# A change to a kernel

A Trainium2 kernel in Tile. Each change is traced through the code before it is run; then its result is given, and at the end why.

## The inputs

From the reference program:

~~~python
D_MODEL = 1024
BATCH = 1
SEQ = 1024
DEPTH = 1
DEC_BATCH = 8
DEC_SEQ = 4
PAST_LEN = 8192
PAGE_SIZE = 128
D_LRU = D_MODEL // 2
LRU_BLOCKS = 8
LRU_BW = D_LRU // LRU_BLOCKS
CONV_W = 4
LRU_C = 8.0
D_RWKV = D_MODEL - D_LRU
RWKV_HEAD = 64
RWKV_HEADS = D_RWKV // RWKV_HEAD
R_DECAY = 64
R_ICLR = 64
R_GATE = 128
D_MIX = D_LRU + D_RWKV
RWKV_PROJ_W = 3 * D_RWKV + R_DECAY + R_ICLR + R_GATE
IN_W = 2 * D_LRU + RWKV_PROJ_W
D_FF = 256 * ((8 * D_MODEL // 3 + 255) // 256)
N_MOD = 9
NORM_EPS = 1e-6
GN_EPS = 64e-5
L2_EPS = 1e-12
kernel_name = "hybrid_rglru_rwkv7_adaln_step"
~~~

The reference program's inputs, by name, type and shape:

~~~text
x_prompt: float32 [1, 1024, 1024]
x_sample: float32 [8, 4, 1024]
c_prompt: float32 [1, 1024]
c_sample: float32 [8, 1024]
state_lru_conv: float32 [1, 8, 3, 512]
state_lru_h: float32 [1, 8, 512]
state_rwkv_shift: float32 [1, 8, 1792]
state_rwkv_wkv: float32 [1, 8, 8, 64, 64]
w_ada: float32 [1, 1024, 9216]
b_ada: float32 [1, 9216]
ffn1_norm: float32 [1, 1024]
ffn1_w_gate: float32 [1, 1024, 2816]
ffn1_w_up: float32 [1, 1024, 2816]
ffn1_w_down: float32 [1, 2816, 1024]
mix_norm: float32 [1, 1024]
w_in: float32 [1, 1024, 2816]
w_out: float32 [1, 1024, 1024]
lru_conv_w: float32 [1, 4, 512]
lru_conv_b: float32 [1, 512]
lru_wx: float32 [1, 8, 64, 64]
lru_bx: float32 [1, 512]
lru_wa: float32 [1, 8, 64, 64]
lru_ba: float32 [1, 512]
lru_lambda: float32 [1, 512]
rwkv_mu: float32 [1, 1792]
rwkv_w0: float32 [1, 512]
rwkv_w2: float32 [1, 64, 512]
rwkv_a0: float32 [1, 512]
rwkv_a2: float32 [1, 64, 512]
rwkv_g2: float32 [1, 128, 512]
rwkv_k_k: float32 [1, 512]
rwkv_k_a: float32 [1, 512]
rwkv_r_k: float32 [1, 8, 64]
rwkv_ln_w: float32 [1, 512]
rwkv_ln_b: float32 [1, 512]
ffn2_norm: float32 [1, 1024]
ffn2_w_gate: float32 [1, 1024, 2816]
ffn2_w_up: float32 [1, 1024, 2816]
ffn2_w_down: float32 [1, 2816, 1024]
final_norm: float32 [1024]
~~~

## The kernel

This version passes the check below. Parts that the changes do not touch are left out, as marked.

~~~python
import numpy as np
from contextlib import ExitStack, contextmanager
import concourse.bass as bass
import concourse.tile as tile
from concourse import mybir
F32 = mybir.dt.float32
F32R = mybir.dt.float32r
AF = mybir.ActivationFunctionType
ALU = mybir.AluOpType
PSUM = bass.MemoryType.PSUM
D, NP, NB, TS = 1024, 1024, 8, 4
T = NP + NB * TS
KD = D // 128
DFF = 2816
NH = DFF // 128
CH = [(0, 384), (384, 384), (768, 288)]
PL = NP - 768
NORM_EPS = 1e-6
GROUPS = [(0, 3), (3, 4)] + [(g, g + 3) for g in range(4, 22, 3)]
DL = 0.6065306597126334
CL = 64
NC = NP // CL
GN_EPS = 64e-5
L2_EPS = 1e-12
V_N1, V_NM, V_N2, V_NF = 72, 80, 88, 96
V_CW, V_CB, V_BX, V_BA, V_LAM = 104, 120, 124, 128, 132
V_MU, V_W0, V_A0, V_KK, V_KA, V_RK, V_LNW, V_LNB = 136, 150, 154, 158, 162, 166, 170, 174
def trunk(tc, a):
    nc = tc.nc
    es = ExitStack()
    const = es.enter_context(tc.tile_pool(name="const", bufs=1, reuse_waits="tile"))
    PL_, m = {}, {}
    def split(raw, hi, lo):
        nc.scalar.activation(hi, raw, AF.Copy)
        nc.vector.tensor_tensor(lo, raw, hi.bitcast(F32), op=ALU.subtract)
    def weight(src):
        r = PL_["w"].tile([128, 1024], F32, "wr", "wr")
        nc.sync.dma_start(r if len(src.shape) == 2 else r.rearrange("p (k o) -> p k o", k=src.shape[1]), src)
        h = PL_["w"].tile([128, 1024], F32R, "wh", "wh")
        l = PL_["w"].tile([128, 1024], F32R, "wl", "wl")
        split(r, h, l)
        return h, l
    def mm3(ps, parts):
        n = len(parts)
        for i, (wh, wl, xh, xl) in enumerate(parts):
            nc.tensor.matmul(ps, wh, xl, start=(i == 0), stop=False)
            nc.tensor.matmul(ps, wl, xh, start=False, stop=False)
            nc.tensor.matmul(ps, wh, xh, start=False, stop=(i == n - 1))
    class Pool:
        def __init__(self, pool, bufs):
            self.pool, self.bufs = pool, bufs
        def tile(self, shape, dt, tag, name):
            return self.pool.tile(shape, dt, tag=tag, name=name, bufs=self.bufs[tag])
    def opened(ph, name, bufs, **kw):
        return Pool(ph.enter_context(tc.tile_pool(name=name, bufs=1, **kw, reuse_waits="tile")), bufs)
    P = opened(es, "ps", {"mm": 3, "q": 2, "wu": 2, "py": 1}, space=PSUM)
    fn = [0]
    def F(shape, name):
        fn[0] += 1
        return P.tile(shape, F32, tag=("mm", "q", "wu", "mm", "q", "wu", "mm")[fn[0] % 7], name=name)
    def MM(shape, name):
        return P.tile(shape, F32, tag="mm", name=name)
    def PY(shape, name):
        return P.tile(shape, F32, tag="py", name=name)
    vec = const.tile([128, 178], F32, name="vec")
    nc.sync.dma_start(vec, a["vec"])
    cT = const.tile([128, KD, 32], F32, name="cT")
    nc.vector.memset(cT, 0.0)
    ctr = const.tile([128, KD, 9], F32, name="ctr")
    nc.sync.dma_start(ctr, a["cT"])
    nc.scalar.activation(cT[:, :, 0:9], ctr, AF.Silu)
    ones = const.tile([128, 1], F32, name="ones")
    nc.vector.memset(ones, 1.0 / D)
    ident = const.tile([128, 128], F32, name="ident")
    from concourse.masks import make_identity
    make_identity(nc, ident)
    eps = const.tile([128, 1], F32, name="eps")
    nc.vector.memset(eps, NORM_EPS)
    hp = es.enter_context(tc.tile_pool(name="hp", bufs=1, reuse_waits="tile"))
    PL_["mc"] = es.enter_context(tc.tile_pool(name="mc", bufs=1, side="right", reuse_waits="tile"))
    mod = const.tile([128, 72, 9], F32, name="mod")
    E = const.tile([128, 9], F32, name="E")
    nc.vector.tensor_tensor(E, ident[:, 0:9], ident[:, 32:41], op=ALU.add)
    nc.vector.tensor_tensor(E, E, ident[:, 64:73], op=ALU.add)
    nc.vector.tensor_tensor(E, E, ident[:, 96:105], op=ALU.add)
    def ada(b, ps_, sp):
        t0, st = (b, KD) if b < KD else (2 * b, 1)
        ps = ps_([128, 256], "adaps")
        for hf in range(2):
            w = PL_["w"].tile([128, 1024], F32, "wr", "wa").rearrange("p (q o) -> p q o", q=4)
            nc.sync.dma_start(w, a["w_ada"][b, hf])
            for q in range(4):
                nc.tensor.matmul(ps[32 * q:32 * q + 32, :], cT[:, 4 * hf + q, :], w[:, q, :],
                                 start=(hf == 0), stop=(hf == 1), tile_position=(0, 32 * q))
            if hf == 0:
                yield
        r = sp.tile([128, 256], F32, tag="adar", name="adar")
        nc.scalar.activation(r, ps, AF.Copy)
        pt = ps_([128, 2, 9], "adat")
        for j in range(2):
            nc.tensor.matmul(pt[:, j, :], r[:, 128 * j:128 * j + 128], E, start=True, stop=True)
        e = t0 + st + 1
        nc.vector.tensor_tensor(mod[:, t0:e:st, :], pt, vec[:, t0:e:st].unsqueeze(2).to_broadcast([128, 2, 9]), op=ALU.add)
        yield
    def coeff(s, i, k, gcol):
        nc.vector.scalar_tensor_tensor(s[:, k, :], mod[:, 8 * i + k, :], 1.0,
                                       vec[:, gcol + k:gcol + k + 1].to_broadcast([128, 9]), op0=ALU.add, op1=ALU.mult)
    def rstd_of(ci, ps_, sp):
        c, n = CH[ci]
        b = n // 4
        acc = sp.tile([128, n], F32, tag="acc", name="nacc")
        for k in range(KD):
            if k == 0:
                nc.scalar.activation(acc, x[:, 0, c:c + n], AF.Square)
            else:
                sq = sp.tile([128, n], F32, tag="sq", name="nsq")
                nc.scalar.activation(sq, x[:, k, c:c + n], AF.Square)
                nc.vector.tensor_tensor(acc, acc, sq, op=ALU.add)
        ps = ps_([b, 4], "nps")
        for s in range(4):
            nc.tensor.matmul(ps[:, s:s + 1], acc[:, b * s:b * s + b], ones, start=(s == 0), stop=(s == 3))
        rn = sp.tile([128, 4], F32, tag="rn", name="rn")
        nc.scalar.activation(rn[0:b], ps, AF.Sqrt, bias=eps[0:b])
        nc.vector.reciprocal(rn[0:b], rn[0:b])
        pb = ps_([128, n], "npb")
        for s in range(4):
            nc.tensor.matmul(pb[:, b * s:b * s + b], rn[0:b, s:s + 1].to_broadcast([b, 128]), ident[0:b, 0:b], start=True, stop=True)
        rs = sp.tile([128, n], F32, tag="rs", name="nrs")
        nc.scalar.activation(rs, pb, AF.Copy)
        return rs
    def norm(k, ci, rs, sc, i_sh, h, sp):
        c, n = CH[ci]
        np_ = n if ci < 2 else PL
        t = sp.tile([128, n], F32, tag="t", name="nt")
        sh = mod[:, 8 * i_sh + k, :]
        nc.vector.scalar_tensor_tensor(t[:, 0:np_], x[:, k, c:c + np_], sc[:, k, 0:1], rs[:, 0:np_],
                                       op0=ALU.mult, op1=ALU.mult)
        hi, lo = h[ci][0][:, k, 0:np_], h[ci][1][:, k, 0:np_]
        nc.scalar.activation(hi, t[:, 0:np_], AF.Identity, bias=sh[:, 0:1])
        nc.vector.scalar_tensor_tensor(lo, t[:, 0:np_], sh[:, 0:1], hi.bitcast(F32), op0=ALU.add, op1=ALU.subtract)
    def norm_samples(rs, sc, i_sh, h, sp):
        t = sp.tile([128, KD, 32], F32, tag="t", name="nts")
        tk = t.rearrange("p k (b s) -> p k b s", b=NB)
        xs = x[:, :, NP:T]
        nc.vector.tensor_tensor(t, xs, rs[:, PL:PL + 32].unsqueeze(1).to_broadcast([128, KD, 32]), op=ALU.mult)
        nc.vector.tensor_tensor(tk, tk, sc[:, :, 1:9].unsqueeze(3).to_broadcast([128, KD, NB, TS]), op=ALU.mult)
        nc.vector.tensor_tensor(tk, tk, mod[:, 8 * i_sh:8 * i_sh + 8, 1:9].unsqueeze(3).to_broadcast([128, KD, NB, TS]), op=ALU.add)
        split(t, h[2][0][:, :, PL:PL + 32], h[2][1][:, :, PL:PL + 32])
    def acc_x(ps, ci, ob, g, gs):
        c, n = CH[ci]
        np_ = n if ci < 2 else PL
        nc.vector.scalar_tensor_tensor(x[:, ob, c:c + np_], ps[:, 0:np_], g[:, ob, 0:1], x[:, ob, c:c + np_],
                                       op0=ALU.mult, op1=ALU.add)
        if np_ < n:
            nc.vector.tensor_tensor(sacc[:, ob, :], ps[:, np_:n], sacc[:, ob, :], op=ALU.add)
    sacc = const.tile([128, KD, 32], F32, name="sacc")
    def add_samples(g):
        sv = sacc.rearrange("p k (b s) -> p k b s", b=NB)
        nc.vector.tensor_tensor(sv, sv, g[:, :, 1:9].unsqueeze(3).to_broadcast([128, KD, NB, TS]), op=ALU.mult)
        nc.vector.tensor_tensor(x[:, :, NP:T], x[:, :, NP:T], sacc, op=ALU.add)
    def ffn(pre, h, gc, sp, hid, done, bg=iter(())):
        nc.vector.memset(sacc, 0.0)
        for g0, g1 in GROUPS:
            ms = list(range(g0, g1))
            hid_t = []
            for m in ms:
                wg = weight(a[pre + "_w_gate"][m])
                next(bg, None)
                wu = weight(a[pre + "_w_up"][m])
                next(bg, None)
                fh = hid.tile([128, T], F32R, tag="fh", name="fh")
                fl = hid.tile([128, T], F32R, tag="fl", name="fl")
                hid_t.append((fh, fl))
                for ci, (c, n) in enumerate(CH):
                    pg = F([128, n], "pg")
                    pu = F([128, n], "pu")
                    for ps, w in ((pg, wg), (pu, wu)):
                        mm3(ps, [(w[0][:, 128 * k:128 * k + 128], w[1][:, 128 * k:128 * k + 128],
                                  h[ci][0][:, k], h[ci][1][:, k]) for k in range(KD)])
                    sg = sp.tile([128, n], F32, tag="t", name="sg")
                    nc.scalar.activation(sg, pg, AF.Silu)
                    hf = sp.tile([128, n], F32, tag="t", name="hf")
                    nc.vector.tensor_tensor(hf, pu, sg, op=ALU.mult)
                    split(hf, fh[:, c:c + n], fl[:, c:c + n])
            wd = []
            for m in ms:
                wd.append(weight(a[pre + "_w_down"][m]))
                next(bg, None)
            last = g1 == NH
            for ci, (c, n) in enumerate(CH):
                for ob in range(KD):
                    ps = F([128, n], "pd")
                    mm3(ps, [(wd[j][0][:, 128 * ob:128 * ob + 128], wd[j][1][:, 128 * ob:128 * ob + 128],
                              hid_t[j][0][:, c:c + n], hid_t[j][1][:, c:c + n]) for j in range(len(ms))])
                    acc_x(ps, ci, ob, gc, None)
                if last and ci == 2:
                    add_samples(gc)
                if last:
                    done(ci)
    dram = es.enter_context(tc.tile_pool(name="dram", bufs=1, space=bass.MemoryType.DRAM))
    RW = 2304
    dC = [dram.tile([NP, RW], F32, name=f"dc{h}") for h in range(2)]
    MN = (256, 0)
    OV = (0, 2048)
    O2, OT, OG = 1024, 1536, 1792
    dKs = dram.tile([2, 2, 32, 2, 192], F32, name="dks")
    dM = dram.tile([4, NC, 128, 64], F32, name="dm")
    dGs = dram.tile([2, 2, 32, 2, 128], F32, name="dgs")
    dAs = dram.tile([128, 4, 2, 32], F32, name="das")
    dBV = dram.tile([2, 64, 2, 2, T], F32, name="dbv")
    dY = dram.tile([4, 128, T], F32, name="dy")
    dT1 = dram.tile([4, NC, 2, 32, 32], F32, name="dt1")
    def rows(h, off, n):
        return dC[h][:, off:off + n].rearrange("(c s) f -> s c f", s=CL)
    def smp(ap, w=TS):
        return ap.rearrange("p (b s) -> p b s", s=w)
    def chk(ap, w=CL):
        return ap.rearrange("p (c s) -> p c s", s=w)
    def mixer_consts():
        m = {}
        g2 = PL_['mc'].tile([128, 512], F32, name="g2w")
        nc.sync.dma_start(g2, a["g2"])
        m["g2"] = g2
        for n, sh in (("cmask", [128, 128]), ("smask", [32, 64]), ("bmask", [128, NB]), ("shiftT", [128, 14, NB]),
                      ("convT", [128, 4, NB, 3]), ("h0T", [128, 4, NB])):
            m[n] = PL_['mc'].tile(sh, F32, name=n)
            nc.sync.dma_start(m[n], a[n])
        bo = PL_['mc'].tile([128, 128], F32, name="bo")
        nc.vector.memset(bo, 0.0)
        nc.vector.memset(bo[0:64, 0:64], 1.0)
        nc.vector.memset(bo[64:128, 64:128], 1.0)
        m["bo"] = bo
        hv = PL_['mc'].tile([128, 178], F32, name="hv")
        nc.vector.tensor_scalar(hv, vec, 0.5, None, op0=ALU.mult)
        m["hv"] = hv
        om = PL_['mc'].tile([128, 14], F32, name="om")
        nc.vector.tensor_scalar(om, vec[:, V_MU:V_MU + 14], -1.0, 1.0, op0=ALU.mult, op1=ALU.add)
        m["om"] = om
        oka = PL_['mc'].tile([128, 4], F32, name="oka")
        nc.vector.tensor_scalar(oka, hv[:, V_KA:V_KA + 4], -1.0, 1.0, op0=ALU.mult, op1=ALU.add)
        m["oka"] = oka
        m["shO"] = PL_['mc'].tile([128, 14, 9], F32, name="shO")
        m["cvO"] = PL_['mc'].tile([128, 4, 9, 3], F32, name="cvO")
        m["hO"] = PL_['mc'].tile([128, 4, 9], F32, name="hO")
        m["pc"] = PL_['mc'].tile([128, NC, 4], F32, name="pc")
        m["pcs"] = PL_['mc'].tile([128, 4, NB], F32, name="pcs")
        e2 = PL_['mc'].tile([128, 1], F32, name="gneps")
        nc.vector.memset(e2, GN_EPS)
        m["gneps"] = e2
        lam = vec[:, V_LAM:V_LAM + 4]
        t = [PL_['mc'].tile([128, 4], F32, name=f"spt{i}") for i in range(5)]
        nc.scalar.activation(t[0], lam, AF.Abs)
        nc.scalar.activation(t[0], t[0], AF.Exp, scale=-1.0)
        nc.vector.tensor_scalar(t[1], t[0], 2.0, None, op0=ALU.add)
        nc.vector.reciprocal(t[1], t[1])
        nc.vector.tensor_tensor(t[1], t[0], t[1], op=ALU.mult)
        nc.vector.tensor_tensor(t[2], t[1], t[1], op=ALU.mult)
        nc.vector.memset(t[3], 1.0 / 21)
        for d in range(19, 0, -2):
            nc.vector.tensor_tensor(t[3], t[3], t[2], op=ALU.mult)
            nc.vector.tensor_scalar(t[3], t[3], 1.0 / d, None, op0=ALU.add)
        nc.vector.tensor_tensor(t[3], t[3], t[1], op=ALU.mult)
        nc.vector.tensor_scalar(t[4], lam, -1.0, 0.0, op0=ALU.mult, op1=ALU.max)
        nc.vector.scalar_tensor_tensor(t[4], t[3], 2.0, t[4], op0=ALU.mult, op1=ALU.add)
        m["sp4"] = PL_['mc'].tile([128, 4], F32, name="sp4")
        m["nsp8"] = PL_['mc'].tile([128, 4], F32, name="nsp8")
        nc.vector.tensor_scalar(m["sp4"], t[4], 4.0, None, op0=ALU.mult)
        nc.vector.tensor_scalar(m["nsp8"], t[4], -8.0, None, op0=ALU.mult)
        m["wg"] = []
        for n in ("lru_wx", "lru_wa"):
            w = PL_['mc'].tile([128, 4, 128], F32, name=n)
            nc.vector.memset(w, 0.0)
            for p in range(2):
                nc.sync.dma_start(w[64 * p:64 * p + 64, :, 64 * p:64 * p + 64],
                                  a[n].rearrange("(f p) i j -> p i f j", p=2)[p])
            m["wg"].append(w)
        return m
    def proj(*tis):
        W = [weight(a["w_in"][ti]) for ti in tis]
        for ci, (c, n) in enumerate(CH):
            for j, w in enumerate(W):
                ps = MM([128, n], "pj") if len(W) == 1 else F([128, n], "pj")
                mm3(ps, [(w[0][:, 128 * k:128 * k + 128], w[1][:, 128 * k:128 * k + 128],
                          h2[ci][0][:, k], h2[ci][1][:, k]) for k in range(KD)])
                yield (ci, c, n, ps) if len(W) == 1 else (j, ci, c, n, ps)
    def evac_pad(R, pad, ps, ci, c, n):
        w = pad + TS
        o_ = pad + NP
        if ci < 2:
            nc.scalar.activation(R[:, pad + c:pad + c + n], ps, AF.Copy)
        else:
            nc.scalar.activation(R[:, pad + c:pad + NP], ps[:, 0:PL], AF.Copy)
            nc.scalar.activation(smp(R[:, o_:o_ + NB * w], w)[:, :, pad:w], smp(ps[:, PL:n]), AF.Copy)
    class Shifted:
        def __init__(self, mi):
            self.mi = mi
            self.xs = S("xs")
        def put(self, ci, c, n, ps):
            mi, xs = self.mi, self.xs
            mu = vec[:, V_MU + mi:V_MU + mi + 1]
            add = lambda o, p: nc.vector.scalar_tensor_tensor(o, p, mu, o, op0=ALU.mult, op1=ALU.add)
            np_ = n if ci < 2 else PL
            nc.scalar.activation(xs[:, c:c + n], ps, AF.Copy, scale=m["om"][:, mi:mi + 1])
            add(xs[:, c + 1:c + np_], ps[:, 0:np_ - 1])
            if ci > 0:
                add(xs[:, c:c + 1], self.edge)
            if ci < 2:
                self.edge = PL_["sm_"].tile([128, 1], F32, tag="edge", name="edge", bufs=4)
                nc.vector.tensor_copy(self.edge, ps[:, n - 1:n])
            else:
                sv, pv = smp(xs[:, NP:T]), smp(ps[:, PL:n])
                add(sv[:, :, 1:4], pv[:, :, 0:3])
# ... lines 313 to 315 left out
        def end(self):
            return self.xs
    def shifted(mi, wi):
        s = Shifted(mi)
        for p in proj(wi):
            s.put(*p)
        return s.end()
    qn = [0]
    def Q(shape, name):
        qn[0] += 1
        return P.tile(shape, F32, tag=("q", "wu")[qn[0] % 2], name=name)
    def gram(src, X, incl, swap):
        for c0 in range(0, NC, 8):
            pg = Q([128, 8, CL], "pgm")
            for c in range(8):
                t0 = CL * (c0 + c)
                for par in range(2):
                    v, o = slice(64 * par, 64 * par + 64), 64 * (par ^ swap)
                    nc.tensor.matmul(pg[o:o + 64, c], src[v, t0:t0 + CL], X[v, t0:t0 + CL], start=True, stop=True,
                                     tile_position=(64 * par, o))
            gm = PL_['sm_'].tile([128, 8, CL], F32, tag="gm", name="gm")
            nc.vector.tensor_tensor(gm, pg, m["cmask"][:, 64 * incl:64 * incl + 64].unsqueeze(1).to_broadcast([128, 8, CL]), op=ALU.mult)
            yield c0, gm
    def state_side(hp_, j, X):
        for h in range(2):
            nc.gpsimd.dma_start(rows(h, MN[h] + 128 * (4 * h + hp_) + 64 * j, CL), chk(X[64 * h:64 * h + 64, 0:NP]))
    def value_side(hp_, j, c0, gm):
        for h in range(2):
            nc.gpsimd.dma_start(rows(h, MN[h] + 128 * (4 * (1 - h) + hp_) + 64 * j, CL)[:, c0:c0 + 8], gm[64 * h:64 * h + 64])
    def prep_k(hp_, wa, k_=None):
        col = lambda t, i: t[:, i + hp_:i + hp_ + 1]
        k_ = shifted(4 + hp_, 12 + hp_) if k_ is None else k_
        th, ta = Lg("th"), S("ta")
        for ci, (c, n) in enumerate(CH):
# ... lines 350 to 367 left out
        rn = PL_['sm_'].tile([128, 9, 2], F32, tag="rn", name="rn")
        for s in range(9):
            n = 128 if s < 8 else 32
            nc.tensor.matmul(st[0:n, s, :], kk[:, 128 * s:128 * s + n], m["bo"][:, 0:128:64], start=True, stop=True)
        for ap in (lambda t: t[:, 0:8, :], lambda t: t[0:32, 8, :]):
            nc.scalar.activation(ap(rn), ap(st), AF.Sqrt)
            nc.vector.tensor_scalar(ap(rn), ap(rn), L2_EPS, None, op0=ALU.max)
            nc.vector.reciprocal(ap(rn), ap(rn))
        for s0 in (0, 4, 8):
            ns = 4 if s0 < 8 else 1
            w = 512 if s0 < 8 else 32
            pb = Q([128, w], "pb")
            for s in range(s0, s0 + ns):
                n = 128 if s < 8 else 32
                for j in range(2):
                    nc.tensor.matmul(pb[64 * j:64 * j + 64, 128 * (s - s0):128 * (s - s0) + n],
# ... lines 384 to 387 left out
        A = S("A")
# ... lines 389 to 396 left out
        D_ = nc.gpsimd.dma_start
# ... lines 398 to 405 left out
    def grams_s(hp_, j, kt, bt, X):
        pg = [Q([32, 2, 32], "pgs") for par in range(2)]
        for kb, src in ((0, kt), (1, bt)):
            for par in range(2):
                v = slice(64 * par, 64 * par + 64)
                nc.tensor.matmul(pg[par][:, kb], src[v, NP:T], X[v, NP:T], start=True, stop=True, tile_position=(64 * par, 0))
        for par in range(2):
            gm = PL_['sm_'].tile([32, 2, 32], F32, tag="gms", name="gms")
            nc.vector.tensor_tensor(gm, pg[par], m["smask"][:, 32 * j:32 * j + 32].unsqueeze(1).to_broadcast([32, 2, 32]), op=ALU.mult)
            nc.gpsimd.dma_start(dGs[par, hp_ % 2, :, hp_ // 2].rearrange("s (k j t) -> s k j t", k=2, j=2)[:, :, j], gm)
    def prep_rv(hp_, kt, bt, Pp, Ps):
        col = lambda t, i: t[:, i + hp_:i + hp_ + 1]
        D_ = nc.gpsimd.dma_start
# ... lines 419 to 425 left out
        rk = PL_['sm_'].tile([128, 128], F32, tag="rk", name="rk")
        nc.vector.tensor_scalar(rk, m["bo"], col(vec, V_RK), None, op0=ALU.mult)
        for c0, gm in gram(kt, r_, 1, 1):
            value_side(hp_, 1, c0, gm)
# ... lines 430 to 434 left out
        for ci, (c, n) in enumerate(CH):
# ... lines 436 to 440 left out
        for s in range(9):
            n = 128 if s < 8 else 32
            pt = Q([128, 3, 128], "ptr")
            for j, src in enumerate((kt, bt, v_)):
                nc.tensor.transpose(pt[0:n, j, :], src[:, 128 * s:128 * s + n], ident)
            if s % 4 == 0:
                kb = PL_['sm_'].tile([128, 4, 2, 3, 64], F32, tag="kbv", name="kbv")
# ... lines 448 to 451 left out
                for par in range(2):
                    o2 = O2 + 64 * (4 * par + hp_)
                    for j, h, off in ((0, 1 - par, MN[1 - par] + o2), (1, par, MN[par] + o2), (2, 1 - par, OV[1 - par] + 64 * hp_)):
                        nc.scalar.dma_start(dC[h][128 * (s - 3):128 * (s + 1), off:off + 64].rearrange("(b r) f -> r b f", r=128), kb[:, :, par, j])
    def trow(par, g, s0, t0):
        off = MN[par] + OT + 64 * g + t0
        return dC[par][:, off:off + 32].rearrange("(c s) t -> c s t", s=CL)[:, s0:s0 + 32]
    def inverse(b):
        D_ = nc.gpsimd.dma_start
        M = PL_["iv"].tile([128, 32, 32], F32, tag="iM", name="iM")
        Tt = PL_["iv"].tile([128, 1024], F32, tag="iT", name="iT")
        tmp = PL_["iv"].tile([128, 1024], F32, tag="iX", name="iX")
        T3 = Tt.rearrange("p (s t) -> p s t", t=32)
        parts = [(32 * (2 * par + h), par, h, 64 * par + 32 * h) for par in range(2) for h in range(2)]
        mb = dM[2 * b:2 * b + 2].rearrange("g c s t -> (g c) s t")
        for q, par, h, r0 in parts:
            nc.sync.dma_start(M[q:q + 32], mb[:, r0:r0 + 32, 32 * h:32 * h + 32])
        nc.vector.memset(Tt, 0.0)
        nc.vector.memset(Tt[:, 0:1024:33], 1.0)
        for t in range(1, 32):
            tv = tmp[:, 0:t * t].rearrange("p (i j) -> p i j", j=t)
            nc.vector.tensor_tensor(tv, T3[:, 0:t, 0:t], M[:, 0:t, t].unsqueeze(1).to_broadcast([128, t, t]), op=ALU.mult)
            nc.vector.tensor_reduce(T3[:, 0:t, t:t + 1], tv, axis=mybir.AxisListType.X, op=ALU.add)
        nc.vector.tensor_copy(tmp.rearrange("p (t s) -> p t s", s=32), T3.rearrange("p s t -> p t s"))
        gc = slice(2 * b, 2 * b + 2)
        for q, par, h, r0 in parts:
            for g in range(2):
                D_(trow(par, 2 * b + g, 32 * h, 32 * h), T3[q + 16 * g:q + 16 * g + 16])
            if h == 0:
                D_(dT1[gc, :, par].rearrange("g c t s -> (g c) t s"), tmp[q:q + 32].rearrange("p (t s) -> p t s", s=32))
        return M, tmp
    def last_on(*engines):
        tr = nc.cur_bb.bb.instructions
        return [next(i for i in reversed(tr) if i.engine == e.engine) for e in engines]
    def merge(b, M, tmp):
        D_ = nc.gpsimd.dma_start
        st = ExitStack()
        for i in last_on(nc.tensor, nc.scalar, nc.sync):
            st.enter_context(tc.issue_after(i))
        mb = dM[2 * b:2 * b + 2].rearrange("g c s t -> (g c) s t")
        gc = slice(2 * b, 2 * b + 2)
        MA = M
        TX = tmp.rearrange("p (n t) -> p n t", t=32)
        for par in range(2):
            r0 = 64 * par
            nc.sync.dma_start(MA[r0:r0 + 32], mb[:, r0:r0 + 32, 32:64].rearrange("n s t -> s n t"))
            nc.sync.dma_start(TX[r0:r0 + 32], dT1[gc, :, par].rearrange("g c s t -> s (g c) t"))
            for g in range(2):
                nc.sync.dma_start(TX[r0 + 32:r0 + 64, NC * g:NC * g + NC], trow(par, 2 * b + g, 32, 32).rearrange("c s t -> s c t"))
        for half in range(2):
            pa = P.tile([128, NC, 32], F32, tag="py", name="pa")
            for n in range(NC):
                for par in range(2):
                    r0 = 64 * par
                    nc.tensor.matmul(pa[r0 + 32:r0 + 64, n, :], MA[r0:r0 + 32, NC * half + n, :], TX[r0:r0 + 32, NC * half + n, :],
                                     start=True, stop=True, tile_position=(r0, r0 + 32))
            for par in range(2):
                r0 = 64 * par + 32
                nc.scalar.activation(MA[r0:r0 + 32, NC * half:NC * half + NC], pa[r0:r0 + 32], AF.Copy)
        for half in range(2):
            pa = P.tile([128, NC, 32], F32, tag="py", name="pa")
            for n in range(NC):
                for par in range(2):
                    r0 = 64 * par
                    nc.tensor.matmul(pa[r0:r0 + 32, n, :], MA[r0 + 32:r0 + 64, NC * half + n, :], TX[r0 + 32:r0 + 64, NC * half + n, :],
                                     start=True, stop=True, tile_position=(r0 + 32, r0))
            for par in range(2):
                r0 = 64 * par
                nc.scalar.activation(TX[r0:r0 + 32, NC * half:NC * half + NC], pa[r0:r0 + 32], AF.Copy)
                D_(trow(par, 2 * b + half, 0, 32).rearrange("c s t -> s c t"), TX[r0:r0 + 32, NC * half:NC * half + NC])
        st.close()
    QS = [(q, q // 2, q % 2, slice(32 * q, 32 * q + 32)) for q in range(4)]
    def vterm(ps, gm, kb, stop):
        for g2 in range(2):
            for q, par, g1, qs in QS:
                nc.tensor.matmul(ps[qs, g2, :], gm[qs, g2, 0:32], kb[qs, g2, 128:192], start=(g2 == 0), stop=stop and g2 == 1,
                                 tile_position=(32 * q, 32 * q))
    def mterm(ps, gm, U):
        for g2 in range(2):
            for q, par, g1, qs in QS:
                nc.tensor.matmul(ps[qs, g2, :], gm[qs, g2, 64:96], U[qs, g2, :], start=True, stop=True, tile_position=(32 * q, 32 * q))
    def yterm(ps, gm, kb, U, j, start, stop):
        for g2 in range(2):
            for q, par, g1, qs in QS:
                nc.tensor.matmul(ps[qs, g2, :], gm[qs, g2, 32 + 64 * j:64 + 64 * j], kb[qs, g2, 128:192] if j == 0 else U[qs, g2, :],
                                 start=start and g2 == 0, stop=stop and g2 == 1, tile_position=(32 * q, 32 * q))
    def pairs(f):
        for g in range(4):
            for par in range(2):
                f(g, par, slice(64 * par, 64 * par + 64), g == 0)
    def chain():
        mm = nc.tensor.matmul
        def load(c):
            ch = PL_['rg'].tile([128, 2560], F32, tag="ch", name="ch")
            X2 = PL_['rg'].tile([128, 8, 64], F32, tag="X2", name="X2")
            for h in range(2):
                r = slice(64 * h, 64 * h + 64)
                nc.scalar.dma_start(ch[r, 256 * h:256 * h + RW], dC[h][CL * c:CL * c + CL])
                nc.scalar.dma_start(X2[r, 4 - 4 * h:8 - 4 * h].rearrange("p g v -> p (g v)"), dC[h][CL * c:CL * c + CL, OV[h]:OV[h] + 256])
            x1 = lambda par: ch[:, 0:256].rearrange("p (g v) -> p g v", g=4) if par else ch[:, 2304:2560].rearrange("p (g v) -> p g v", g=4)
            v4 = lambda o, n: ch[:, 256 + o:256 + o + n].rearrange("p (g t) -> p g t", t=64)
            return x1, X2, ch[:, 256:1280].rearrange("p (h j t) -> p h j t", h=8, j=2), v4(O2, 512), v4(OT, 256), v4(OG, 256)
        fill = w_out()
        late, ready, wait, F0, FN = None, 0, 0, 5, 1
        def need(n):
            nonlocal wait
            for _ in range(n):
                if c >= F0 and ready >= wait:
                    wait = next(fill, 0) or 0
        hot = lambda: tc.high_priority(3000)
        with hot():
            nxt = load(0)
        for par in range(2):
            nc.vector.memset(nxt[0](par)[64 * par:64 * par + 64], 0.0)
        for c in range(NC):
            x1, X2, L1, L2, tt, g2_ = nxt
            with hot():
                nxt = load(c + 1) if c + 1 < NC else None
                pcb = m["pc"][:, c, :].unsqueeze(2).to_broadcast([128, 4, 64])
                Sd = PL_['stp'].tile([128, 4, 64], F32, tag="Sd", name="Sd")
# ... lines 572 to 574 left out
                pw = P.tile([128, 4, 64], F32, tag="wu", name="pw")
                pairs(lambda g, par, v, st: mm(pw[v, g], L1[:, 4 * par + g, 0], x1(par)[:, g], start=True, stop=True, tile_position=(0, 64 * par)))
                W = PL_['stp'].tile([128, 4, 64], F32, tag="W", name="W")
                nc.scalar.activation(W, pw, AF.Copy)
            need(FN)
            with hot():
                pu = P.tile([128, 4, 64], F32, tag="wu", name="pu")
# ... lines 582 to 585 left out
            if late:
                with hot():
                    post_b(*late)
                late = None
                ready += 2 * CL
            with hot():
                pd = P.tile([128, 4, 64], F32, tag="wu", name="pd")
                pairs(lambda g, par, v, st: mm(pd[v, g], L2[:, 4 * par + g], X2[:, 4 * par + g], start=True, stop=True, tile_position=(0, 64 * par)))
                t = PL_['stp'].tile([128, 4, 64], F32, tag="t", name="St")
                nc.vector.tensor_tensor(t, pd, pcb, op=ALU.mult)
                if nxt:
                    for par in range(2):
                        v = slice(64 * par, 64 * par + 64)
                        nc.vector.tensor_tensor(nxt[0](par)[v], t[v], Sd[v], op=ALU.add)
                else:
                    nc.vector.tensor_tensor(t, t, Sd, op=ALU.add)
                    nc.gpsimd.dma_start(a["p_wkv"], t)
                e = c % 2
                if e == 0:
                    py = P.tile([128, 2, 4, 64], F32, tag="py", name="py")
                pairs(lambda g, par, v, st: mm(py[v, e, g], L1[:, 4 * par + g, 1], x1(par)[:, g], start=st and e == 0, stop=False, tile_position=(0, 64 * par)))
                pairs(lambda g, par, v, st: mm(py[v, e, g], g2_[v, g], X2[v, 4 * par + g], start=False, stop=(g == 3 and e == 1),
                                               tile_position=(64 * par, 64 * par)))
                if e:
# ... lines 610 to 614 left out
    def group_norm(py, nh, o):
        tl = lambda n, sh: o(sh, F32, n)
        mu = tl("gmu", [128, nh])
        nc.vector.tensor_reduce(mu.unsqueeze(2), py, axis=mybir.AxisListType.X, op=ALU.add)
        nc.vector.tensor_scalar(mu, mu, 1.0 / 64, None, op0=ALU.mult)
        yc = tl("yc", [128, nh, 64])
        nc.vector.tensor_tensor(yc, py, mu.unsqueeze(2).to_broadcast([128, nh, 64]), op=ALU.subtract)
# ... lines 622 to 629 left out
    def gated(t0, w, src, o, tag):
# ... lines 631 to 638 left out
        pg = P.tile([128, 4, w], F32, tag=tag, name="pgt")
# ... lines 640 to 644 left out
    def gn_tile(sh, dt, n):
        return PL_["gn_"].tile(sh, dt, tag=n, name=n)
    def post_a(py):
        return group_norm(py, 8, gn_tile)
    def post_b(yc, t0):
        o = gn_tile
        pt = P.tile([128, 2, 2, 2, CL], F32, tag="q", name="ptY")
        for c in range(2):
            for p in range(2):
                nc.tensor.transpose(pt[:, c, p].rearrange("p a t -> p (a t)"), yc[:, 4 * c + 2 * p:4 * c + 2 * p + 2].rearrange("p a b -> p (a b)"), ident)
        o1 = gated(t0, 2 * CL, lambda j: pt[:, :, j // 2, j % 2, :], o, "q")
        ci = t0 // 384
        hi, lo = m["y"][ci]
        c = t0 - CH[ci][0]
        split(o1, hi[:, 4:8, c:c + 2 * CL], lo[:, 4:8, c:c + 2 * CL])
# ... lines 660 to 672 left out
    def sample_rwkv():
        late = PL_["mc"].tile([128, 4, 32], F32, name="late")
# ... lines 675 to 678 left out
        def o(sh, dt, n):
            if n == "o1":
                return late
            t, c0, w = lay[n]
            r = t[:, c0:c0 + w]
            if len(sh) == 3:
                r = r.rearrange("p (a b) -> p a b", a=sh[1])
            if len(sh) == 4:
                r = r.rearrange("p (a b c) -> p a b c", a=sh[1], b=sh[2])
            return r
        ar, kb, gm = o([128, 4, 2, 32], F32, "ar"), o([128, 2, 192], F32, "kb"), o([128, 2, 128], F32, "gm")
        S0 = [S("sS", 1024).rearrange("p (g b v) -> p g b v", g=2, b=NB) for _ in range(2)]
        for i in range(2):
            nc.sync.dma_start(S0[i], a["wkvT"][:, 2 * i:2 * i + 2])
        nc.gpsimd.dma_start(ar, dAs)
        nc.gpsimd.dma_start(kb, dKs.rearrange("a g t l f -> (a g t) l f"))
        nc.gpsimd.dma_start(gm, dGs.rearrange("a g t l f -> (a g t) l f"))
        bm = m["bmask"].unsqueeze(2).to_broadcast([128, NB, 64])
        def from_state(j, ps_small):
            out = o([128, 2, 64], F32, f"W{j}")
            nc.vector.tensor_copy(out, ps_small)
            for g2 in range(2):
# ... lines 701 to 706 left out
                t = PL_["iv"].tile([128, 1024], F32, tag="iT", name="sx")[:, 0:512].rearrange("p (b v) -> p b v", b=NB)
# ... lines 708 to 714 left out
        W = from_state(0, pw)
        U = W
        for i in range(TS - 1):
            pu = Q([128, 2, 64], "pus")
            mterm(pu, gm, U)
            U = o([128, 2, 64], F32, f"U{i % 2}")
            nc.vector.tensor_tensor(U, pu, W, op=ALU.add)
        py = Q([128, 2, 64], "pys")
# ... lines 723 to 725 left out
        for g2 in range(2):
            es_ = PL_["iv"].tile([128, 1024], F32, tag="iT", name="se").rearrange("p (j b v) -> p j b v", j=2, b=NB)
            for j in range(2):
                src = kb[:, g2, 128:192] if j == 0 else U[:, g2]
                nc.vector.tensor_tensor(es_[:, j], src.unsqueeze(1).to_broadcast([128, NB, 64]), bm, op=ALU.mult)
            for l in range(2):
# ... lines 732 to 740 left out
                nc.vector.tensor_tensor(S0[g2][:, l], S0[g2][:, l], m["pcs"][:, g, :].unsqueeze(2).to_broadcast([128, NB, 64]), op=ALU.mult)
            nc.sync.dma_start(a["s_wkv"][:, 2 * g2:2 * g2 + 2], S0[g2])
        return late
    def lru(f):
        col = lambda i: vec[:, i + f:i + f + 1]
        R = LR("R", 3 + NP + 56)
# ... lines 747 to 749 left out
        for ci, c, n, ps in proj(f):
# ... lines 751 to 754 left out
        for j in (3, 0, 1, 2):
            w = vec[:, V_CW + 4 * j + f:V_CW + 4 * j + f + 1]
            for out, src in ((xc[:, 0:NP], R[:, j:j + NP]), (smp(xc[:, NP:T]), Rs[:, :, j:j + 4])):
                if j == 3:
                    nc.scalar.activation(out, src, AF.Identity, scale=w, bias=col(V_CB))
                else:
                    nc.vector.scalar_tensor_tensor(out, src, w, out, op0=ALU.mult, op1=ALU.add)
        gx, ga = LR("gx"), LR("ga")
        for ci, (c, n) in enumerate(CH):
            for w, dst, vb in ((m["wg"][0], gx, V_BX), (m["wg"][1], ga, V_BA)):
                ps = P.tile([128, n], F32, tag="mm", name="pgl")
# ... lines 766 to 775 left out
        t = PL_['mc'].tile([128, NB, 1], F32, name=f"lt{f}")
# ... lines 777 to 784 left out
        for ci, c, n, ps in proj(4 + f):
# ... lines 786 to 788 left out
    def w_out():
        for half in range(2):
            W = []
            for og in range(2):
                W.append([weight(a["w_out"][4 * half + 2 * j:4 * half + 2 * j + 2, :, 512 * og:512 * og + 512].rearrange("k p o -> p k o")) for j in range(2)])
                for ci, og_ in [(ci, og) for ci in range(3)] if half == 0 else [] if og == 0 else [(ci, g) for ci in range(3) for g in range(2)]:
                    c, n = CH[ci]
                    if half and og_ == 0:
                        yield min(c + n, NP)
                    for o in range(4):
                        ps = MM([128, n], "po")
                        w = [(W[og_][k // 2], slice(512 * (k % 2) + 128 * o, 512 * (k % 2) + 128 * o + 128)) for k in range(4)]
                        mm3(ps, [(w[k][0][0][:, w[k][1]], w[k][0][1][:, w[k][1]],
                                  m["y"][ci][0][:, 4 * half + k], m["y"][ci][1][:, 4 * half + k]) for k in range(4)])
                        acc_x(ps, ci, 4 * og_ + o, g2c, None)
                        yield 0
                    if half == 1 and og_ == 1:
                        if ci == 2:
                            add_samples(g2c)
                        norm3(ci)
    @contextmanager
    def in_order(engine):
        traced = nc.cur_bb.bb.instructions
        n = len(traced)
        yield
        prev = None
        for i in traced[n:]:
            if i.engine == engine.engine:
                if prev is not None:
                    tc.add_manual_dep(i, prev.name, mybir.DependencyInfo(mybir.DependencyClass.NoSync, mybir.DependencyReason.DATA), reason="order")
                prev = i
    def h_tile(nm, ci):
        return tuple(hp.tile([128, KD, CH[ci][1]], F32R, tag=f"h{ci}{p}", name=f"h{ci}{p}{nm}") for p in "hl")
    def h_tiles(nm):
        return [h_tile(nm, ci) for ci in range(3)]
    def normed(nm, ps_, sp, sc, i_sh):
        h = []
        def done(ci):
            r = rstd_of(ci, ps_, sp)
            h.append(h_tile(nm, ci))
            for k in range(KD):
                norm(k, ci, r, sc, i_sh, h, sp)
            if ci == 2:
                norm_samples(r, sc, i_sh, h, sp)
        return h, done
    xT = a["xT"].rearrange("(k p) t -> p k t", p=128)
    sc1 = const.tile([128, KD, 9], F32, name="sc1")
    sc2 = const.tile([128, KD, 9], F32, name="sc2")
    sc3 = const.tile([128, KD, 9], F32, name="sc3")
    g1c = const.tile([128, KD, 9], F32, name="g1c")
    g3c = const.tile([128, KD, 9], F32, name="g3c")
    g2c = mod[:, 40:48, :]
    dX = dram.tile([128, KD, T], F32, name="dx")
    def ffn_pools(ph):
        hid = ph.enter_context(tc.tile_pool(name="hid", bufs=3, side="right", reuse_waits="tile"))
        sp = opened(ph, "sp", {"t": 3, "sq": 2, "acc": 1, "rs": 2, "adar": 1, "rn": 2}, side="right")
        return hid, sp
    with ExitStack() as ph:
        xp = ph.enter_context(tc.tile_pool(name="xp", bufs=1, reuse_waits="tile"))
        x = xp.tile([128, KD, T], F32, tag="x", name="x")
        PL_["w"] = opened(ph, "wp", {"wr": 3, "wh": 4, "wl": 4}, side="right")
        hid, sp = ffn_pools(ph)
        h1 = h_tiles("1")
        for ci, (c, n) in enumerate(CH):
            nc.sync.dma_start(x[:, :, c:c + n], xT[:, :, c:c + n])
            rs = rstd_of(ci, F, sp)
            for k in range(KD):
                if ci == 0:
                    for _ in ada(k, F, sp):
                        pass
                    coeff(sc1, 1, k, V_N1)
                norm(k, ci, rs, sc1, 0, h1, sp)
        norm_samples(rs, sc1, 0, h1, sp)
        def rest():
            for b in range(KD, 36):
                yield from ada(b, PY, sp)
                if b == 11:
                    nc.scalar.activation(g1c, mod[:, 16:24, :], AF.Copy, scale=0.5)
                if b == 23:
                    for k in range(KD):
                        coeff(sc2, 4, k, V_NM)
                if b == 35:
                    for k in range(KD):
                        coeff(sc3, 7, k, V_N2)
                    nc.scalar.activation(g3c, mod[:, 64:72, :], AF.Copy, scale=0.5)
            m.update(mixer_consts())
        bg = rest()
        h2, norm2 = normed("2", PY, sp, sc2, 3)
        def done(ci):
            norm2(ci)
            c, n = CH[ci]
            nc.sync.dma_start(dX[:, :, c:c + n], x[:, :, c:c + n])
        ffn("ffn1", h1, g1c, sp, hid, done, bg=bg)
        for _ in bg:
            pass
    with ExitStack() as ph:
        PL_["w"] = opened(ph, "w1", {"wr": 1, "wh": 2, "wl": 2}, side="right")
        ml = ph.enter_context(tc.tile_pool(name="ml", bufs=1, side="right", reuse_waits="tile"))
        wa = ph.enter_context(tc.tile_pool(name="wap", bufs=1, reuse_waits="tile")).tile([128, T], F32, name="wa")
        lr = opened(ph, "lr", {"r": 4})
        PL_["iv"] = ph.enter_context(tc.tile_pool(name="iv", bufs=1, reuse_waits="tile"))
        sl = opened(ph, "sl", {"s": 4})
        ll = opened(ph, "ll", {"l": 6})
        PL_["sm_"] = ph.enter_context(tc.tile_pool(name="sm", bufs=2, reuse_waits="tile"))
        def S(name, n=T):
            return sl.tile([128, n], F32, "s", name)
        def Lg(name, n=T):
            return ll.tile([128, n], F32, "l", name)
        def LR(name, n=T):
            return lr.tile([128, n], F32, "r", name)
        m["w2"] = ml.tile([128, 512], F32, name="w2a2")
        nc.sync.dma_start(m["w2"], a["w2a2"])
        first = [Shifted(12), Shifted(4)]
        for j, *p in proj(20, 12):
            first[j].put(*p)
        xw = first[0].end()
        nc.scalar.activation(wa[0:64], xw[0:64], AF.Tanh)
        nc.scalar.activation(wa[64:128], xw[64:128], AF.Copy)
        rst = m["rst"] = ml.tile([128, T], mybir.dt.bfloat16, name="rst")
        nc.vector.memset(rst, 1.0)
        nc.vector.memset(rst[:, 0:NP:CL], 0.0)
        nc.vector.memset(rst[:, NP:T:TS], 0.0)
        kp = {}
        k0 = first[1].end()
        z = PL_["sm_"].tile([128, 8, CL], F32, tag="gm", name="zt").rearrange("p a b -> p (a b)")[0:32].rearrange("p (c t) -> p c t", t=32)
# ... lines 914 to 917 left out
        def gate():
            xg = shifted(13, 21)
            sgd = PL_["mc"].tile([128, T], F32, tag="sgd", name="sgd")
            nc.scalar.activation(sgd, xg, AF.Tanh, scale=0.5)
            nc.vector.tensor_scalar(sgd, sgd, 0.5, 0.5, op0=ALU.mult, op1=ALU.add)
            m["sgd"] = sgd
        iv = {}
        for st in "K0 K1 I0 L0 R0 K2 M0 L1 R1 K3 I1 G0 R2 R3 M1 S0 L2 L3".split():
            n = int(st[1])
            if st[0] == "K":
                kp[n] = prep_k(n, wa, None if n else k0)
            elif st[0] == "R":
                prep_rv(n, *kp[n])
# ... lines 931 to 936 left out
            elif st[0] == "G":
                gate()
            else:
                late = sample_rwkv()
    PL_["w"] = opened(es, "w2", {"wr": 1, "wh": 4, "wl": 4}, side="right")
    x = es.enter_context(tc.tile_pool(name="xp2", bufs=1, reuse_waits="tile")).tile([128, KD, T], F32, tag="x", name="x2")
    with ExitStack() as ph:
        PL_["rg"] = ph.enter_context(tc.tile_pool(name="rg", bufs=2, side="right", reuse_waits="tile"))
# ... lines 945 to 948 left out
        for c, n in CH:
            nc.sync.dma_start(x[:, :, c:c + n], dX[:, :, c:c + n])
        with ExitStack() as yx:
            yp = yx.enter_context(tc.tile_pool(name="yp", bufs=2, side="right", reuse_waits="tile"))
            for f in range(4):
                yr = yp.tile([128, T], F32, tag="yr", name="yr")
                nc.sync.dma_start(yr, dY[f])
                for ci, (c, n) in enumerate(CH):
                    split(yr[:, c:c + n], m["y"][ci][0][:, f], m["y"][ci][1][:, f])
        split(late, m["y"][2][0][:, 4:8, PL:PL + 32], m["y"][2][1][:, 4:8, PL:PL + 32])
        sp = opened(ph, "sp2", {"t": 2, "sq": 2, "acc": 1, "rs": 1, "rn": 1}, side="right")
        h3, norm3 = normed("3", MM, sp, sc3, 6)
        with in_order(nc.tensor):
            chain()
        nc.sync.dma_start(a["shO"], m["shO"])
        nc.sync.dma_start(a["cvO"], m["cvO"])
        nc.sync.dma_start(a["hO"], m["hO"])
    with ExitStack() as ph:
        hid, sp = ffn_pools(ph)
        yT = a["yT"].rearrange("(k p) t -> p k t", p=128)
        def final(ci):
            c, n = CH[ci]
            r = rstd_of(ci, PY, sp)
            yo = hp.tile([128, KD, n], F32, tag=f"h{ci}h", name="yo")
            for k in range(KD):
                nc.vector.scalar_tensor_tensor(yo[:, k], x[:, k, c:c + n], vec[:, V_NF + k:V_NF + k + 1], r, op0=ALU.mult, op1=ALU.mult)
                if k % 4 == 3:
                    nc.sync.dma_start(yT[:, k - 3:k + 1, c:c + n], yo[:, k - 3:k + 1])
        ffn("ffn2", h3, g3c, sp, hid, final)
    es.close()
def layout(i):
    f = lambda n: np.asarray(i[n])
    L = {}
    xt = np.concatenate([f("x_prompt").reshape(NP, D), f("x_sample").reshape(NB * TS, D)], 0)
    L["xT"] = xt.T
    c = np.concatenate([f("c_prompt"), f("c_sample")], 0)
    L["cT"] = c.T.reshape(KD, 128, 9).transpose(1, 0, 2)
    w = f("w_ada")[0].reshape(2, 4, 128, 72, 128)
    order = [t for j in range(KD) for t in (j, KD + j)] + list(range(2 * KD, 72))
    L["w_ada"] = w[:, :, :, order].reshape(2, 4, 128, 36, 256).transpose(3, 0, 2, 1, 4)
    for p in ("ffn1", "ffn2"):
        for n in ("gate", "up"):
            L[f"{p}_w_{n}"] = f(f"{p}_w_{n}")[0].reshape(KD, 128, NH, 128).transpose(2, 1, 0, 3).reshape(NH, 128, 1024)
# ... lines 992 to 994 left out
    L["w_out"] = f("w_out")[0][np.concatenate([np.arange(512), 512 + perm])].reshape(KD, 128, D)
    pm = lambda n, v: v[..., perm] if n in ("rwkv_ln_w", "rwkv_ln_b") else v
    vs = [pm(n, f(n)).reshape(-1, 128) for n in ("b_ada", "ffn1_norm", "mix_norm", "ffn2_norm", "final_norm", "lru_conv_w", "lru_conv_b",
          "lru_bx", "lru_ba", "lru_lambda", "rwkv_mu", "rwkv_w0", "rwkv_a0", "rwkv_k_k", "rwkv_k_a", "rwkv_r_k", "rwkv_ln_w", "rwkv_ln_b")]
# ... lines 999 to 1005 left out
    L["wkvT"] = f("state_rwkv_wkv")[0].reshape(NB, 4, 2, 64, 64).transpose(2, 4, 1, 0, 3).reshape(128, 4, NB, 64)
    p, t = np.arange(128)[:, None] % CL, np.arange(CL)[None, :]
    L["cmask"] = np.concatenate([t > p, t >= p], 1).astype(np.float32)
    p, t = np.arange(128)[:, None] % 32, np.arange(32)[None, :]
    L["smask"] = (np.concatenate([t > p, t >= p], 1) & np.tile(p // TS == t // TS, (1, 2)))[0:32].astype(np.float32)
    L["bmask"] = (p // TS == np.arange(NB)[None, :]).astype(np.float32)
    return {k: np.ascontiguousarray(v) for k, v in L.items()}
_OUTS = {"yT": (D, T), "p_wkv": (128, 4, 64), "s_wkv": (128, 4, NB, 64), "shO": (128, 14, 9), "cvO": (128, 4, 9, 3), "hO": (128, 4, 9)}
def kernel(**inputs):
    import concourse.bacc as bacc
    from concourse.bass_utils import run_bass_kernel_spmd
    arrays = layout(inputs)
    nc = bacc.Bacc("TRN2", target_bir_lowering=False, num_devices=1)
    a = {}
    for n, v in arrays.items():
        a[n] = nc.dram_tensor(f"in_{n}", v.shape, mybir.dt.from_np(v.dtype), kind="ExternalInput").ap()
    for n, shape in _OUTS.items():
        a[n] = nc.dram_tensor(f"out_{n}", shape, F32, kind="ExternalOutput").ap()
    with tile.TileContext(nc, schedule_with_timeline_sim=True) as tc:
        trunk(tc, a)
    r = run_bass_kernel_spmd(nc, [{f"in_{n}": v for n, v in arrays.items()}], core_ids=[0]).results[0]
# ... lines 1027 to 1038 left out
~~~

## The check

Each version is built for the chip and then run in the instruction-level simulator with its race detector on. The run must end, and the outputs must be finite and agree with the reference within bounds. A version can fail by a data race, a semaphore race, a deadlock, NaN or inf, wrong values, a read of memory that it has not written, or a refusal by the build. The simulator fills memory that was never written with NaN and refuses most reads of bytes that still belong to an earlier tile. Tile gives a tile its slot at its first write; tiles of one tag take their slots in the order in which the code first writes them, while other ready work may be reordered; a deadlock over slots is found when the kernel is built.

## Change 1, to the kernel above

~~~diff
--- before.py
+++ after.py
@@ -62,6 +62,9 @@
         return P.tile(shape, F32, tag="mm", name=name)
     def PY(shape, name):
         return P.tile(shape, F32, tag="py", name=name)
+    def last_on(*engines):
+        tr = nc.cur_bb.bb.instructions
+        return [next(i for i in reversed(tr) if i.engine == e.engine) for e in engines]
     vec = const.tile([128, 178], F32, name="vec")
     nc.sync.dma_start(vec, a["vec"])
     cT = const.tile([128, KD, 32], F32, name="cT")
@@ -158,15 +161,15 @@
         sv = sacc.rearrange("p k (b s) -> p k b s", b=NB)
         nc.vector.tensor_tensor(sv, sv, g[:, :, 1:9].unsqueeze(3).to_broadcast([128, KD, NB, TS]), op=ALU.mult)
         nc.vector.tensor_tensor(x[:, :, NP:T], x[:, :, NP:T], sacc, op=ALU.add)
-    def ffn(pre, h, gc, sp, hid, done, bg=iter(())):
+    def ffn(pre, h, gc, sp, hid, done, bg=iter(()), w0=None):
         nc.vector.memset(sacc, 0.0)
         for g0, g1 in GROUPS:
             ms = list(range(g0, g1))
             hid_t = []
             for m in ms:
-                wg = weight(a[pre + "_w_gate"][m])
+                wg = w0[0] if w0 and m == 0 else weight(a[pre + "_w_gate"][m])
                 next(bg, None)
-                wu = weight(a[pre + "_w_up"][m])
+                wu = w0[1] if w0 and m == 0 else weight(a[pre + "_w_up"][m])
                 next(bg, None)
                 fh = hid.tile([128, T], F32R, tag="fh", name="fh")
                 fl = hid.tile([128, T], F32R, tag="fl", name="fl")
@@ -480,9 +483,6 @@
             if h == 0:
                 D_(dT1[gc, :, par].rearrange("g c t s -> (g c) t s"), tmp[q:q + 32].rearrange("p (t s) -> p t s", s=32))
         return M, tmp
-    def last_on(*engines):
-        tr = nc.cur_bb.bb.instructions
-        return [next(i for i in reversed(tr) if i.engine == e.engine) for e in engines]
     def merge(b, M, tmp):
         D_ = nc.gpsimd.dma_start
         st = ExitStack()
@@ -849,14 +849,20 @@
         PL_["w"] = opened(ph, "wp", {"wr": 3, "wh": 4, "wl": 4}, side="right")
         hid, sp = ffn_pools(ph)
         h1 = h_tiles("1")
+        w0 = []
         for ci, (c, n) in enumerate(CH):
-            nc.sync.dma_start(x[:, :, c:c + n], xT[:, :, c:c + n])
+            with ExitStack() as late_:
+                if ci:
+                    late_.enter_context(tc.issue_after(last_on(nc.sync)[0]))
+                nc.sync.dma_start(x[:, :, c:c + n], xT[:, :, c:c + n])
             rs = rstd_of(ci, F, sp)
             for k in range(KD):
                 if ci == 0:
                     for _ in ada(k, F, sp):
                         pass
                     coeff(sc1, 1, k, V_N1)
+                    if k in (3, 5):
+                        w0.append(weight(a["ffn1_w_gate" if k == 3 else "ffn1_w_up"][0]))
                 norm(k, ci, rs, sc1, 0, h1, sp)
         norm_samples(rs, sc1, 0, h1, sp)
         def rest():
@@ -871,14 +877,15 @@
                     for k in range(KD):
                         coeff(sc3, 7, k, V_N2)
                     nc.scalar.activation(g3c, mod[:, 64:72, :], AF.Copy, scale=0.5)
-            m.update(mixer_consts())
+            with tc.issue_after(last_on(nc.sync)[0]):
+                m.update(mixer_consts())
         bg = rest()
         h2, norm2 = normed("2", PY, sp, sc2, 3)
         def done(ci):
             norm2(ci)
             c, n = CH[ci]
             nc.sync.dma_start(dX[:, :, c:c + n], x[:, :, c:c + n])
-        ffn("ffn1", h1, g1c, sp, hid, done, bg=bg)
+        ffn("ffn1", h1, g1c, sp, hid, done, bg=bg, w0=w0)
         for _ in bg:
             pass
     with ExitStack() as ph:
~~~

### Trace

1. Hunks in order.
   - `last_on` moves from beside `merge` to the top of `trunk`, body unchanged.
   - `ffn` gains `w0=None`; for m == 0 it takes `w0[0]`/`w0[1]` instead of calling `weight`. Tags wr, wh, wl.
   - The old `last_on` is removed.
   - In the first phase, the x chunk loads for ci = 1, 2 go under `tc.issue_after(last_on(nc.sync)[0])`, and two `weight` calls are added at k = 3 and k = 5 of ci = 0.
   - `mixer_consts()` runs under `issue_after` of the latest sync instruction.
   - `ffn("ffn1", ...)` is passed `w0=w0`.

2. Names. `last_on` reads only `nc`, and it is now bound before both the first phase and `merge`, so `merge`'s call `last_on(nc.tensor, nc.scalar, nc.sync)` still resolves. It indexes `reversed(tr)` through `next(...)`, which needs at least one matching instruction. At ci = 1 the sync engine has already traced the vec, ctr, x chunk 0, w_ada and weight loads. The lookup therefore succeeds.

3. Contents and order of `w0`. At k = 3, `"ffn1_w_gate" if k == 3 else "ffn1_w_up"` selects gate block 0; at k = 5 it selects up block 0. Both appends sit under `if ci == 0`, so the list ends with exactly two pairs. `weight` returns `(h, l)`, and `ffn` uses `w[0]`, `w[1]` of each pair. The source `[0]` is [128, 1024], two dims, so the DMA goes to `r` as before. In `ffn`, m == 0 occurs only in group (0, 3), and the test is `w0 and m == 0`. For ffn2, `w0` is None and `weight` runs normally. Nothing gets the wrong matrix.

4. Could the wh/wl slots be recycled before m = 0 reads them? Both tags have 4 buffers. The sequence of first writes is gate0, up0, gate1, up1, gate2. `ada` takes only wr, so nothing else intervenes in wh or wl. gate2 takes gate0's slot, and its write must wait for the m = 0 matmuls over all three chunks, which are traced before it. That is the old sequence, only begun sooner. The phase's pool `wp` stays open until after `ffn`, so the early handles remain valid.

5. wr with 3 buffers. New order: ada 0..3 gives 8 tiles, gate raw is the 9th, ada 4 and 5 give four, up raw is the 14th, ada 6 and 7 give four. Gate raw's slot is free again once `split` has done its scalar Copy and vector subtract. Those two write wh slot 0 and wl slot 0, which are free at that point, and need only the DMA. An ada tile is released by its four matmuls, which need cT and a PSUM tile. Does any of this need ffn work? No: wh and wl have two free slots left even after both early pairs. In `ffn`, the first two `next(bg)` now take wr tiles for ada(8), halves 0 and 1, after ada(7), with gate1 following. Each has a releasable predecessor.

6. PSUM rotation. `fn[0]` advances only in `F`, and `weight` calls no `F`. The tag sequence mm, q, wu for adaps, adat, nps and npb is unchanged, so no new bank sharing arises.

7. Ordering edge at ci = 1. The latest sync instruction is the second half load of ada(7), `nc.sync.dma_start(w, a["w_ada"][b, hf])` with b = 7, hf = 1. Can that load depend on x chunk 1? It waits on a wr slot, released by matmuls on cT or by the up split. PSUM slots on that path may wait for earlier `adar` copies and `mod` writes, or for chunk 0's nps and npb evacuations, these last two fed by x[:, :, 0:384]. Chunk 1 columns 384:768 are first read by `rstd_of(1, ...)`, traced later. At ci = 2 the latest sync instruction is the chunk 1 load itself, with no slot wait. The edges point backwards in trace order and form no cycle.

8. Does the edge take the place of a data wait? `issue_after` adds a NoSync edge; the Tile tracker still gives the reads of x their DMA waits, as `x` is an ordinary tile. The Trainium skill's DMA page says that placing two DMAs on one queue does not order their completion; here the two write different tiles (wr against x) and no reader relies on their relative completion.

9. Where does `mixer_consts` land? `rest` yields 2 × 28 = 56 times, so the 57th `next` enters it. The groups consume 9 (m 0..2), 3 (m 3), then 9 each: 9 + 3 + 5 × 9 = 57, which is the call after `weight(a["ffn1_w_down"][18])`. The latest sync instruction is that raw load. It needs a wr slot behind down[17], down[16] and ada loads. Their splits need wh slots held by m = 17's gate and up, whose matmuls need h1 and hid. No instruction on that path reads an mc tile, so the constants can safely sit behind it.

10. Does the new context stay open across a `yield`? `mixer_consts` is a plain function, and the `with` encloses only it, so no later ffn instruction acquires the edge by accident. The same holds for `late_`, which encloses a single `dma_start`. Inside `mixer_consts`, the lru_wx loads follow a vector memset of `w`; that data wait remains, and the memset, on another engine, gets no edge from the sync instruction. The memset does not wait for anything later on sync.

11. Operands and space. The added weight work is the existing DMA, ScalarE Copy to F32R and VectorE subtract, all in SBUF. No tile, tag or buffer count is added, so pool sizes do not grow. `mod` writes and `coeff(sc1, ...)` still precede `norm(k, ...)`; the inserted `weight` touches neither.

12. Forecast. No fault was found. The riskiest new access is the m = 0 matmul read of weights split much earlier; it is closed because gate2, the first to reclaim slot 0, must wait for the m = 0 matmuls, and `ada` uses only wr. The next risk, a cycle through the issue edges, is closed because each target load depends only on earlier work. The version is expected to pass.

Verdict before the run: it passes the check (chance of passing: 93 in 100).

### Result

The version passed the check.

## Why change 1 passed

A near version read memory that it had not written, or went out of bounds:

~~~text
RuntimeError: Attempt to read data for sbuf tensor g1c_103 (id: 18) accessed memory that's uninitialized
~~~

From that version to this one:

~~~diff
--- before.py
+++ after.py
@@ -168,11 +168,8 @@
             hid_t = []
             for m in ms:
-                if w0 and m == 0:
-                    wg, wu = w0
-                else:
-                    wg = weight(a[pre + "_w_gate"][m])
-                    next(bg, None)
-                    wu = weight(a[pre + "_w_up"][m])
-                    next(bg, None)
+                wg = w0[0] if w0 and m == 0 else weight(a[pre + "_w_gate"][m])
+                next(bg, None)
+                wu = w0[1] if w0 and m == 0 else weight(a[pre + "_w_up"][m])
+                next(bg, None)
                 fh = hid.tile([128, T], F32R, tag="fh", name="fh")
                 fl = hid.tile([128, T], F32R, tag="fl", name="fl")
~~~

The tightest place is `g1c`. It is written by `rest()`, which advances only through `next(bg, None)` until `ffn("ffn1", ...)` returns; the loop `for _ in bg` comes after that. `ada` yields twice, so b = 8 to 11 give 8 yields, and the ninth call resumes past b = 11 and runs `nc.scalar.activation(g1c, mod[:, 16:24, :], AF.Copy, scale=0.5)`. Group (0, 3) makes 3 × 2 calls after gate and up weights and 3 after down weights: exactly 9. The last stands just before the first `acc_x(ps, ci, ob, gc, None)`, which reads `gc`, that is `g1c`. There is no call to spare.

The near version took `wg, wu = w0` for m == 0 and skipped both `next(bg, None)`. Group (0, 3) then made 7 calls, so `acc_x` was traced before any write of `g1c`; the message names `g1c_103` as uninitialized. This version replaces only the weight and leaves both calls unconditional.

The deciding rule comes from the code, with the message confirming it: the tracker can order a read only after a write already traced. The early pairs stay intact because gate2, the first to reclaim gate0's slot in `wh` and `wl`, must wait for the m = 0 matmuls, as every later tile must wait for the last use of the tile whose slot it takes. The `issue_after` edges point to earlier sync instructions only.

On a chip. No chip run of this version is shown, and a pass in the simulator leaves that open.

The trace in hindsight. The forecast was right, but no step closed the tightest risk. Step 9 came nearest: it counted 9 calls in the first group and 57 up to `mixer_consts`, both correct, yet never asked which call writes `g1c` against the first `acc_x`. Step 8 is false in "the two write different tiles (wr against x)": that holds at ci = 1, but at ci = 2 the earlier instruction is the chunk 1 load, so both write `x`, in disjoint columns 384:768 and 768:1056. The result settles the slot and edge doubts of steps 4, 5, 7 and 9 for the build and simulator. No step rested on left-out lines.

To carry over. When a change hoists work out of a loop that also steps a background generator, count the `next` calls left before the first read of each tile the generator writes, here 9 needed for `g1c`.
